# Transformer block with retention, gated convolution and product-key expert layer

A Trainium2 kernel in raw Bass, and a series of changes to it. Each change is traced through the code, then its result is given.

The kernel runs retention, a convolution branch and a product-key expert layer on five engine programs that share hand-placed SBUF bytes and are ordered only by semaphores. Weights are loaded by SP, split into high and low parts by ACT and Pool, and multiplied by PE in three products. For the expert layer, 128 tiles of `peer_uT` pass through four `tile_raw` slots, with ACT, Pool, PE and SP counting them in `tile_high`, `tile_low`, `tile_used` and `tile_loaded`. Meanwhile DVE selects the top 16 keys per head, and Pool gathers expert rows for the last token block into two buffers of three slots, tracked by `g_loaded` and `g_free`. ACT applies one Exp between tile steps, after `exp_in` reports that DVE has finished selecting.

## The inputs

The reference program's inputs, by name, type and shape:

~~~text
x: float32 [1, 512, 1024]
c: float32 [1, 1024]
positions: int32 [1, 512]
w_ada: float32 [1, 1024, 6144]
b_ada: float32 [1, 6144]
norm_mix_gain: float32 [1, 1024]
w_in: float32 [1, 1024, 7168]
ret_gn_gain: float32 [1, 1024]
w_dw: float32 [1, 31, 1, 1024]
b_dw: float32 [1, 1024]
conv_ln_gain: float32 [1, 1024]
conv_ln_bias: float32 [1, 1024]
w_pw2: float32 [1, 1024, 1024]
w_out: float32 [1, 1024, 1024]
norm_ffn_gain: float32 [1, 1024]
w_peer_q: float32 [1, 1024, 2048]
peer_subkeys1: float32 [1, 128, 128]
peer_subkeys2: float32 [1, 128, 128]
peer_u: float32 [1, 16384, 1024]
peer_v: float32 [1, 16384, 1024]
final_norm_gain: float32 [1024]
~~~

## The kernel

This version passes the check below. Parts that the changes do not touch are left out, as marked.

~~~python
from contextlib import ExitStack
import numpy as np
import concourse.bass as bass
from concourse import mybir
ALU = mybir.AluOpType
ACT = mybir.ActivationFunctionType
F32 = mybir.dt.float32
F32R = mybir.dt.float32r
U32 = mybir.dt.uint32
I32 = mybir.dt.int32
AX_X = mybir.AxisListType.X
P = 128
KB = 1024
EPS = 1e-6
ROPE_BASE = 10000.0
RET_HEADS = 4
PEER_HEADS = 8
TOPK = 16
TURN_1 = 6.28125
TURN_2 = 0.00193500518798828125
TURN_3 = float(2 * np.pi - TURN_1 - TURN_2)
ROUND_MAGIC = float(3 << 22)
SIN_LIMIT = 3.1415925
VERY_LOW = -3.0e38
def shape_tables():
# ... lines 26 to 31 left out
    cols = [causal.reshape(P, -1), full.reshape(P, -1), np.eye(P),
            np.tile(inv_freq, (P, 1)), np.tile(np.arange(P), (P, 1))]
    return np.concatenate(cols, axis=1).astype(np.float32)
def wait_apart(eng, sem, count, holding):
    count = count if isinstance(count, int) else eng.to_reg(count)
    eng.wait_ge(holding, 1)
    eng.wait_ge(sem, count)
class Steps:
    def __init__(self, eng, sem):
        self.eng, self.sem, self.n, self.var, self.per = eng, sem, 0, None, 0
    def inc(self, instruction):
        instruction.then_inc(self.sem, 1)
        self.n += 1
    def wait(self):
        self.eng.wait_ge(self.sem, self.n if self.var is None else self.var * self.per + self.n)
    def wait_apart(self):
        if self.var is None:
            self.wait()
        else:
            wait_apart(self.eng, self.sem, self.var * self.per + self.n, self.sem)
    def do(self, instruction):
        self.inc(instruction)
        self.wait()
    def loop(self, var, per):
        self.var, self.per, self.start = var, per, self.n
    def end(self, rounds):
        assert self.n == self.start + self.per, (self.n - self.start, self.per)
        self.n, self.var = self.start + self.per * rounds, None
def block_program(nc, x, c, positions, w_ada, b_ada, norm_mix_gain, w_in, ret_gn_gain, w_dw, b_dw,
                  conv_ln_gain, conv_ln_bias, w_pw2, w_out, norm_ffn_gain, w_peer_q, peer_subkeys1,
                  peer_subkeys2, peer_u, peer_uT, peer_v, final_norm_gain, tables, out):
    T, D = x.shape[1], x.shape[2]
    NB = T // P
    KD = D // P
    HU = KD // 2
    NC = 512
    TAPS = w_dw.shape[1]
    PAD = TAPS - 1
    TAPS_FIRST = 10
    NKEYS, DHALF = peer_subkeys1.shape[1], peer_subkeys1.shape[2]
    DKEY = 2 * DHALF
    DV = D // RET_HEADS
    QKV = 2 * RET_HEADS * P
    TILES = peer_uT.shape[0]
    ND = NB - 1
    TD = ND * P
    GT = 8
    GROUPS = TD // GT
    GB = P // GT
    TB = 20
    PIECES = 8
    RAW = 4
    W_TILE = 64
    NPAIR = PEER_HEADS * TOPK
    NG = 3
    G_BODY = NPAIR // NG
    G_REST = NPAIR - NG * G_BODY
    EARLY = 2 * PEER_HEADS
    HEAD_TILES = W_TILE // PEER_HEADS
    U_USES = (G_BODY // 2 + 1, G_BODY // 2)
    assert NB == 4 and KD == 8 and DHALF == P and NKEYS == P and DV == 2 * P and PEER_HEADS * TOPK == P and TILES == NKEYS
    with ExitStack() as ctx:
        def sem(name):
            return ctx.enter_context(nc.semaphore(name))
        def at(name, shape, offset, dt=F32):
            return nc.alloc_sbuf_tensor_at(name, shape, dt, offset=16 * KB + 512 + offset)[:]
        R = [i * 16 * KB for i in range(7)] + [113 * KB, 129 * KB]
        W = 145 * KB
# ... lines 100 to 126 left out
        w_raw = at("w_raw", [P, 2, HU, NC], W)
        w_hi = at("w_hi", [P, 2, HU, NC], W + 16 * KB, F32R)
        w_lo = at("w_lo", [P, 2, HU, NC], W + 32 * KB, F32R)
        tile_raw = [at(f"tile_raw{n}", [P, KD, P], R[3] + 4 * n * KB) for n in range(2)]
        tile_raw += [at(f"tile_raw{n}", [P, KD, T], R[n - 2])[:, :, TD:T] for n in range(2, RAW)]
        def by_k(tile):
            return tile.rearrange("p (k e) -> p k e", k=KD)
        tile_hi = at("tile_hi", [P, 2, D], W + 32 * KB, F32R)
        gathered = [at(f"gathered{n}", [P, D], o) for n, o in enumerate(
            (R[3] + 8 * KB, W + 52 * KB, W + 48 * KB, W + 28 * KB, W + 40 * KB, W + 44 * KB))]
        scores = at("scores", [P, 2 * PEER_HEADS, T], R[4])
        stage = at("stage", [P, NKEYS, P], R[4])
        acts_in, routes_in = (at(n, [P, RAW, TD], R[4] + 6 * i * KB) for i, n in enumerate(("acts_in", "routes_in")))
        weighted = at("weighted", [P, 2, TD], R[4] + 12 * KB)
        wt_hi, wt_lo = (at(n, [P, 2, TD], R[4] + (16 + 4 * i) * KB, F32R) for i, n in enumerate(("wt_hi", "wt_lo")))
        out_buf = at("out_buf", [P, NB, D], R[4] + 24 * KB)
        yacc = at("yacc", [P, D], R[4] + 40 * KB)
        pairs = at("pairs", [P, 3, NB, P], R[8])
        pairsT = at("pairsT", [P, 3, TD], R[8] + 6 * KB)
# ... lines 146 to 155 left out
        onehot = at("onehot", [P, 2, NB * TOPK, TOPK], R[6] + 8 * KB)
        def placer(start, end):
            state = [start]
            def place(name, shape, dt=F32):
                t = at(name, shape, state[0], dt)
                state[0] += (int(np.prod(shape[1:])) * 4 + 31) // 32 * 32
                assert state[0] <= end, (name, state[0])
                return t
            return place
# ... lines 165 to 167 left out
        NT = 2 * RET_HEADS * P + P + P // 2 + P
# ... lines 169 to 175 left out
        NS = NB * RET_HEADS
# ... lines 177 to 192 left out
        HP = RET_HEADS * P
# ... lines 194 to 198 left out
        acts_dram = nc.dram_tensor("acts_dram", [TILES, P, TD], F32, kind="Internal").ap()
        routes_dram = nc.dram_tensor("routes_dram", [TILES, P, TD], F32, kind="Internal").ap()
        ps = ctx.enter_context(nc.psum_tensor("ps", [P, 8, NC], F32))
# ... lines 202 to 241 left out
        JOB = {name: n for n, name in enumerate(jobs)}
        def job_bank(*job):
            return ps[:, 4 + JOB[job] % 4, :]
        def job_may_start(pe, *job):
            if JOB[job] >= 4:
                pe.wait_ge(job_free[JOB[job] % 4], JOB[job] // 4)
        def job_is_ready(eng, *job):
            eng.wait_ge(job_ready, JOB[job] + 1)
        def job_freed(*job):
            return job_free[JOB[job] % 4]
        def job_is_read(eng, *job):
            eng.wait_ge(job_free[JOB[job] % 4], JOB[job] // 4 + 1)
        GLU_COL = QKV + 2 * D
        N_GLU, N_TOK = 2 * D // NC, (w_in.shape[2] - 2 * D) // NC
        N_LOW = GLU_COL // NC
        PW = 1 + N_GLU + N_TOK
        WO = PW + D // NC
        WQ = WO + D // NC
        N_WQ = w_peer_q.shape[2] // NC
        N_CH = WQ + N_WQ
        GATE_R = 1 + N_GLU + N_LOW
        GATE_C = GATE_R + D // NC
# ... lines 264 to 266 left out
        def bank_is_read(eng, ch, i):
            eng.wait_ge(bank_free[i], ch + 1)
        block = ctx.enter_context(nc.Block())
        @block.sync
        def _(sp):
            def weight_unit(view, col, unit, half, first=False):
                if not first:
                    sp.wait_ge(w_low, unit - 1)
                sp.dma_start(w_raw[:, half], view[:, HU * half:HU * half + HU, bass.ds(col, NC)]).then_inc(w_loaded[half], 16)
            def ada_unit(a):
                part, j = divmod(a, KD)
                if a >= 2:
                    sp.wait_ge(ada_used, a - 1)
                sp.dma_start(ada_w[:, a % 2], w_ada_v[:, j, part * 2 * D:(part + 1) * 2 * D]).then_inc(ada_in[a % 2], 16)
            sp.dma_start(cond, c.rearrange("a (p j) -> p (a j)", j=KD)).then_inc(c_in, 16)
            for a in range(KD):
                ada_unit(a)
# ... lines 284 to 292 left out
            with sp.Fori(0, N_TOK - N_LOW) as ch:
                for half in range(2):
                    weight_unit(w_in_v, ch * NC + (GLU_COL + 2 * D), ch * 2 + (2 * (N_GLU + N_LOW) + half), half)
            for n, view in enumerate((w_pw_v, w_out_v)):
                for ch in range(D // NC):
                    for half in range(2):
                        weight_unit(view, ch * NC, 2 * (N_GLU + N_TOK + 2 * n + ch) + half, half)
                if n == 0:
                    job_is_ready(sp, "ret", RET_HEADS - 1, 1)
                    sp.dma_start(x1, x[0].rearrange("(b p) d -> p b d", p=P)).then_inc(x_again, 16)
            with sp.Fori(0, N_WQ) as ch:
                for half in range(2):
                    weight_unit(w_q_v, ch * NC, ch * 2 + (2 * (WQ - 1) + half), half)
            def load_tile(table, tile, raw, n, first=False):
                if not first:
                    sp.wait_ge(tile_low, n - (RAW - 1))
                sp.dma_start(tile_raw[raw], table[tile]).then_inc(tile_loaded[raw], 16)
            def write_acts(n, slot):
                sp.wait_ge(acts_ready, n + 1)
                sp.dma_start(acts_dram[n], acts[:, slot]).then_inc(acts_written[slot], 16)
            job_is_ready(sp, "h2T", 2 * NB - 1)
            for raw in range(2):
                load_tile(peer_uT, raw, raw, raw, first=True)
            sp.wait_ge(scores_ready, 4 * (N_WQ - 1) + 1)
            for raw in range(2, RAW):
                load_tile(peer_uT, raw, raw, raw, first=True)
            with sp.Fori(0, TILES // RAW - 1) as four:
                for j in range(RAW):
                    load_tile(peer_uT, four * RAW + (RAW + j), j, four * RAW + (RAW + j))
                    write_acts(four * RAW + j, j % 2)
            v_view = peer_v[0].rearrange("(t p) (k e) -> t p k e", p=P, k=KD)
            def load_weighted(four, j, first=False):
                m = four * RAW + j
                if not first:
                    sp.wait_ge(wt_ready, m - (RAW - 1))
                sp.dma_start(acts_in[:, j], acts_dram[m]).then_inc(weighted_in[j], 16)
                sp.dma_start(routes_in[:, j], routes_dram[m]).then_inc(weighted_in[j], 16)
            for j in range(RAW):
                load_tile(v_view, j, j, TILES + j)
                write_acts(TILES - RAW + j, j % 2)
            sp.wait_ge(stage_written, 16 * PIECES * ND)
            for j in range(RAW):
                sp.wait_ge(acts_written[j % 2], (j // 2 + 1) * 16)
                load_weighted(0, j, first=True)
            for slot in range(2):
                sp.wait_ge(acts_written[slot], 16 * TILES // 2)
            sp.wait_ge(dots_done, 1)
            sp.dma_start(row, final_norm_gain.partition_broadcast(P)).then_inc(row_in, 16)
            with sp.Fori(1, TILES // RAW) as four:
                for j in range(RAW):
                    load_weighted(four, j)
                    load_tile(v_view, four * RAW + j, j, four * RAW + (TILES + j))
            out_v = out[0].rearrange("(b p) d -> p b d", p=P)
            for b in range(NB):
                sp.wait_ge(out_ready, b + 1)
                sp.dma_start(out_v[:, b], out_buf[:, b]).then_inc(out_written, 16)
            sp.wait_ge(out_written, 16 * NB)
        @block.gpsimd
        def _(pool):
            pool.memset(ada_acc1, 0.0).then_inc(zeroed, 1)
# ... lines 353 to 356 left out
            def low_part(u, half):
                pool.wait_ge(w_high, u + 1)
                pool.tensor_tensor(w_lo[:, half], w_raw[:, half], w_hi[:, half].bitcast(F32),
                                   ALU.subtract).then_inc(w_low, 1)
# ... lines 361 to 379 left out
            with pool.Fori(WQ, N_CH - 1) as ch:
                for half in range(2):
                    low_part(ch * 2 + half, half)
            def tile_low_part(n, raw):
                pool.wait_ge(tile_high, n + 1)
                pool.tensor_tensor(by_k(tile_lo[:, raw % 2]), tile_raw[raw], by_k(tile_hi[:, raw % 2].bitcast(F32)),
                                   ALU.subtract).then_inc(tile_low, 1)
            def gather(table, slot, index, free):
                if free is not None:
                    wait_apart(pool, g_free[slot], free, glu_zero)
                pool.indirect_dma_start(out=gathered[slot], out_offset=None, in_=table,
                                        in_offset=bass.IndirectOffsetOnAxis(ap=index, axis=0)
                                        ).then_inc(g_loaded[slot], 16)
            def u_round(r, buf, use, tile, raw, slots=NG, first=False):
                for slot in range(slots if not first else 0):
                    wait_apart(pool, g_loaded[buf * NG + slot], use * 16, glu_zero)
                pool.tensor_copy(expert_u[:, buf, 0:slots], experts[:, bass.ds(r * NG, slots)]).then_inc(index_copied, 1)
                early = first and buf == 0
                if not early:
                    tile_low_part(tile, raw)
                wait_apart(pool, index_copied, r + 1, glu_zero)
                for slot in range(slots):
                    if slot == 1 and not early:
                        tile_low_part(tile + 1, raw + 1)
                    gather(peer_u[0], buf * NG + slot, expert_u[:, buf, slot:slot + 1], None if first else use)
                if early:
                    tile_low_part(tile, raw)
                    tile_low_part(tile + 1, raw + 1)
            def head_tiles(h, first=False):
                rounds_at = 0 if first else 2
                for j in range(0, HEAD_TILES, 2):
                    tile = h * HEAD_TILES + j
                    if j == rounds_at:
                        wait_apart(pool, heads_found, h + 1, glu_zero)
                    if 0 <= j - rounds_at < 4:
                        buf = (j - rounds_at) // 2
                        u_round(h * 2 + buf, buf, h, tile, j % RAW, first=first)
                    else:
                        tile_low_part(tile, j % RAW)
                        tile_low_part(tile + 1, j % RAW + 1)
# ... lines 420 to 425 left out
            LAST = W_TILE + 2 * (G_BODY - EARLY)
            u_round(G_BODY, 0, G_BODY // 2, LAST, 0, slots=G_REST)
            for n in range(LAST + 2, TILES):
                tile_low_part(n, n % RAW)
            def v_round(r, buf, two, tile, raw):
                for slot in range(2):
                    wait_apart(pool, g_loaded[buf * NG + slot], two * 16 + U_USES[buf] * 16, glu_zero)
                pool.tensor_copy(expert_v[:, buf], experts[:, bass.ds(r * 2, 2)]).then_inc(index_copied, 1)
                for slot in range(2):
                    tile_low_part(tile + slot, raw + slot)
                    if slot == 0:
                        wait_apart(pool, index_copied, r + (G_BODY + 2), glu_zero)
                    gather(peer_v[0], buf * NG + slot, expert_v[:, buf, slot:slot + 1], two + U_USES[buf])
# ... lines 439 to 443 left out
        def _(act):
# ... lines 445 to 449 left out
            act.dma_start(pos_i, positions[0].rearrange("(b p) -> p b", p=P),
                          allow_slow_non_contiguous=True).then_inc(pos_in, 16)
            act.wait_ge(zeroed, 3)
            act.dma_start(ada_acc1[0:1, :], b_ada[:, 0:2 * D]).then_inc(b_ada_in, 16)
            act.dma_start(ada_acc2[0:1, :], b_ada[:, 2 * D:6 * D]).then_inc(b_ada_in, 16)
            act.dma_start(cols[0:TAPS, :], w_dw[0, :, 0, :]).then_inc(cols_in, 16)
            for n, v in enumerate((b_dw, conv_ln_gain, conv_ln_bias)):
                act.dma_start(cols[TAPS + n:TAPS + n + 1, :], v).then_inc(cols_in, 16)
            act.wait_ge(c_in, 16)
            act.activation(cond, cond, ACT.Silu).then_inc(silu_c, 1)
            act.wait_ge(x_loaded, 16)
            for b in range(NB):
# ... lines 462 to 464 left out
            for i in range(2):
                job_is_ready(act, "cols", i)
                act.activation(colsT[:, 4 * i:4 * i + 4, :],
                               job_bank("cols", i).rearrange("p (a b) -> p a b", a=4)[:, :, 0:TAPS + 3],
                               ACT.Copy).then_inc(job_freed("cols", i), 1)
            job_is_ready(act, "sub", 0)
            act.activation(skT.rearrange("p a b -> p (a b)"), job_bank("sub", 0)[:, 0:2 * P],
                           ACT.Copy).then_inc(job_freed("sub", 0), 1)
            def square_root(n, dst, src):
                act.wait_ge(var_ready, n)
                act.activation(dst, src, ACT.Sqrt).then_inc(std_ready, 1)
            square_root(1, n_s[:, 0:NB], n_v[:, 0:NB])
            for i in range(2):
                act.wait_ge(bank_ready, i + 1)
                act.activation(shift1[:, i * NC:(i + 1) * NC], ps[:, i], ACT.Copy).then_inc(bank_free[i], 1)
            def transposed_high(kind, dst):
                for n in range(2 * NB):
                    b, half = divmod(n, 2)
                    job_is_ready(act, kind, n)
                    act.activation(dst[:, HU * half:HU * half + HU, b * P:(b + 1) * P],
                                   job_bank(kind, n).rearrange("p (a b) -> p a b", a=HU),
                                   ACT.Copy).then_inc(high_ready, 1)
            def weight_high(ch, half, first=False):
                act.wait_ge(w_loaded[half], 16 * ch)
                if half == 0 and not first:
                    act.wait_ge(half_done, ch - 1)
                if half == 1 and not first:
                    act.wait_ge(bank_ready, 4 * ch)
                act.activation(w_hi[:, half], w_raw[:, half], ACT.Copy).then_inc(w_high, 1)
            transposed_high("hT", hT_hi)
            weight_high(1, 0, first=True)
            weight_high(1, 1, first=True)
            for ch in range(1, PW):
                weight_high(ch + 1, 0)
                k = ch - 1 - N_GLU
                for i in range(4):
# ... lines 501 to 520 left out
                    if branch and ch > GATE_R:
                        bank_is_read(act, ch - 1, i)
                    act.activation(dst, ps[:, i], func).then_inc(gate_written if branch else bank_free[i], 1)
                weight_high(ch + 1, 1)
                if ch == PW - 2:
                    act.wait_ge(gain_applied, NB)
                    for t in range(KD):
                        act.wait_ge(centered, t + 1)
                        if t >= 2:
                            act.wait_ge(conv_done, t - 1)
                        act.activation(squares[:, t % 2], conv[:, t], ACT.Square).then_inc(squared, 1)
                if ch == N_GLU:
                    for i in range(2 * NB):
                        job_is_ready(act, "ada", i)
                        act.activation(mod[:, i // 2, i % 2 * NC:i % 2 * NC + NC], job_bank("ada", i),
                                       ACT.Copy).then_inc(job_freed("ada", i), 1)
                    act.wait_ge(row_used, 1)
                    act.dma_start(row, ret_gn_gain[0].partition_broadcast(P)).then_inc(row_in, 16)
# ... lines 539 to 542 left out
            for n in range(2 * NB):
                b, half = divmod(n, 2)
                job_is_ready(act, "rot", n)
                act.activation((kT if half else qT)[:, :, b * P:(b + 1) * P],
                               job_bank("rot", n).rearrange("p (a b) -> p a b", a=RET_HEADS),
                               ACT.Copy).then_inc(job_freed("rot", n), 1)
            for h in range(RET_HEADS):
                for g in range(NB // 2):
                    job_is_ready(act, "ret", h, g)
                    act.activation(retn[:, 2 * g:2 * g + 2, h * DV:(h + 1) * DV],
                                   job_bank("ret", h, g).rearrange("p (a b) -> p a b", a=2),
                                   ACT.Copy).then_inc(job_freed("ret", h, g), 1)
                for t in range(h * KD // RET_HEADS, (h + 1) * KD // RET_HEADS):
                    act.wait_ge(y_ready, KD)
                    act.activation(conv[:, t], conv[:, t], ACT.Silu, bias=colsT[:, t, TAPS + 2:TAPS + 3],
                                   scale=colsT[:, t, TAPS + 1:TAPS + 2]).then_inc(y_silu, 1)
                    act.wait_ge(y_silu, t + 1)
                    act.activation(hT_hi[:, t], conv[:, t], ACT.Copy).then_inc(y_high, 1)
            square_root(3, n_s, n_v)
            weight_high(PW + 1, 0)
            weight_high(PW + 1, 1)
            act.wait_ge(gain_applied, NB)
            job_is_ready(act, "var", 0)
            act.dma_start(row, norm_ffn_gain[0].partition_broadcast(P)).then_inc(row_in, 16)
            weight_high(WO, 0)
            weight_high(WO, 1)
            transposed_high("mT", hT_hi)
# ... lines 570 to 577 left out
            transposed_high("h2T", hT_hi)
            def query_copy(c, first=False):
                for i in range(4):
                    act.wait_ge(bank_ready, c * 4 + (4 * WQ + i + 1))
                    if not first:
                        act.wait_ge(scores_ready, c * 4)
                    act.activation(queryT[:, i], ps[:, i], ACT.Copy).then_inc(bank_free[i], 1)
            def score_copy(c):
                for i in range(4):
                    act.wait_ge(scores_ready, c * 4 + (i + 1))
                    act.activation(scores[:, bass.ds(c * 4 + i, 1), :].rearrange("p o t -> p (o t)"), ps[:, 4 + i],
                                   ACT.Copy).then_inc(scores_copied, 1)
            weight_high(WQ + 1, 0)
            query_copy(0, first=True)
# ... lines 592 to 602 left out
            score_copy(N_WQ - 2)
            def tile_split(n, raw, use):
                act.wait_ge(tile_loaded[raw], use * 16 + 16)
                if not isinstance(n, int) or n >= 2:
                    act.wait_ge(tile_used, n - 1)
                act.activation(by_k(tile_hi[:, raw % 2]), tile_raw[raw], ACT.Copy).then_inc(tile_high, 1)
            def expert_gelu(n, slot, first=False):
                act.wait_ge(tile_used, n + 1)
                if not first:
                    act.wait_ge(acts_written[slot], (n - slot) * 8)
                act.activation(acts[:, slot], ps[:, 4 + slot, 0:TD], ACT.Gelu_apprx_tanh).then_inc(acts_ready, 1)
            def split_ahead(four, j):
                tile_split(four * RAW + (j + 2), (j + 2) % RAW, four + (j + 2) // RAW)
            def tile_step(four, j, first=False):
                split_ahead(four, j)
                expert_gelu(four * RAW + j, j % 2, first)
            def stage_routes(g, slot, at_token):
                act.wait_ge(routes_ready, g + 1)
                for q in range(2):
                    dst = stage[:, :, bass.ds(at_token + q * GT // 2, GT // 2)]
                    ins = act.activation(dst, ps[:, 2 * slot + q].rearrange("p (t k) -> p k t", k=NKEYS), ACT.Copy)
                ins.then_inc(routes_staged, 1)
            for n in range(2):
                tile_split(n, n, 0)
            score_copy(N_WQ - 1)
            for j in range(RAW):
                tile_step(0, j, first=j < 2)
            with act.Fori(1, W_TILE // RAW - 1) as four:
                for j in range(RAW):
                    tile_step(four, j)
            act.wait_ge(exp_in, 1)
            weights = pairs[:, WT].rearrange("p b n -> p (b n)")
            act.activation(weights, weights, ACT.Exp).then_inc(exp_ready, 1)
            for j in range(RAW):
                tile_step(W_TILE // RAW - 1, j)
            def routes_block(b, first=False):
                with act.Fori(0, GB // RAW) as i:
                    for j in range(RAW):
                        tile_step(i + b * (TB // RAW) + W_TILE // RAW, j)
                        if j == 0 and not first:
                            act.wait_ge(stage_written, b * (16 * PIECES))
                        stage_routes(b * GB + i * RAW + j, j % 2, i * (RAW * GT) + j * GT)
                act.wait_ge(routes_staged, b * GB + GB)
                with act.Fori(GB // RAW, TB // RAW) as i:
                    for j in range(RAW):
                        tile_step(i + b * (TB // RAW) + W_TILE // RAW, j)
                        for q in range(PIECES // (TB - GB)):
                            keys = bass.ds(i * (RAW * NKEYS // (TB - GB)) + (j - GB) * NKEYS // (TB - GB)
                                           + q * NKEYS // PIECES, NKEYS // PIECES)
                            act.dma_start(routes_dram[keys, :, bass.ds(b * P, P)].rearrange("a p t -> p a t"),
                                          stage[:, keys]).then_inc(stage_written, 16)
# ... lines 654 to 659 left out
            def weighted_split(m, slot):
                act.wait_ge(wt_ready, m + 1)
                act.activation(wt_hi[:, slot], weighted[:, slot], ACT.Copy).then_inc(wt_high, 1)
            for slot in range(2):
                weighted_split(slot, slot)
# ... lines 665 to 679 left out
            def product3(dst, stat_, moving, start, stop):
                (sh, sl), (mh, ml) = stat_, moving
                pe.matmul(dst, sh, mh, start=start, stop=False)
                pe.matmul(dst, sh, ml, start=False, stop=False)
                return pe.matmul(dst, sl, mh, start=False, stop=stop)
            def both(hi, lo, *index):
                return hi[index], lo[index]
# ... lines 687 to 702 left out
            def transposes(job, sources):
                job_may_start(pe, *job)
                for n, src in enumerate(sources):
                    mm = pe.transpose(job_bank(*job)[:, n * P:(n + 1) * P], src, ident)
                mm.then_inc(job_ready, 1)
            def token_transposes(kind, src, ready):
                for n in range(2 * NB):
                    b, half = divmod(n, 2)
                    ready(b, half)
                    transposes((kind, n), [src[:, b, (HU * half + k) * P:(HU * half + k + 1) * P] for k in range(HU)])
# ... lines 713 to 806 left out
            def routes_group(g, slot, first=False):
                pe.wait_ge(hot_ready, g + 1)
                if not first:
                    pe.wait_ge(routes_staged, g - 1)
                for t in range(GT):
                    mm = pe.matmul(ps[:, 2 * slot + t * 2 // GT, t % (GT // 2) * P:(t % (GT // 2) + 1) * P],
                                   hot[:, slot, t, 0], hot[:, slot, t, 1], start=True, stop=True)
                mm.then_inc(routes_ready, 1)
# ... lines 815 to 824 left out
            def routes_block(b, first=False):
                if first:
                    for slot in range(2):
                        expert_tile(W_TILE + slot, slot)
                        routes_group(slot, slot, first=True)
                with pe.Fori(1 if first else 0, GB // 2) as i:
                    for slot in range(2):
                        expert_tile(b * TB + i * 2 + (W_TILE + slot), slot)
                        routes_group(b * GB + i * 2 + slot, slot)
                with pe.Fori(GB // 2, TB // 2) as i:
                    for slot in range(2):
                        expert_tile(b * TB + i * 2 + (W_TILE + slot), slot)
# ... lines 837 to 862 left out
        def _(dve):
            st = Steps(dve, dve_steps)
            def root_reciprocal(n, v, s, y, t):
                dve.wait_ge(std_ready, n)
                st.do(dve.reciprocal(y, s))
                st.do(dve.tensor_tensor(t, v, y, ALU.mult))
                st.do(dve.tensor_tensor(t, t, y, ALU.mult))
                st.do(dve.tensor_scalar(t, t, -0.5, 1.5, ALU.mult, ALU.add))
                st.do(dve.tensor_tensor(y, y, t, ALU.mult))
            def token_variance(n):
                dve.wait_ge(sumsq, n * NB)
                dve.tensor_scalar(n_v[:, 0:NB], n_s[:, 0:NB], 1.0 / D, EPS, ALU.mult, ALU.add).then_inc(var_ready, 1)
                dve.wait_ge(var_ready, {1: 1, 2: 4, 3: 5}[n])
            def transposed_low(kind, dst_hi, dst_lo, before):
                for n in range(2 * NB):
                    b, half = divmod(n, 2)
                    dve.wait_ge(high_ready, before + n + 1)
                    part = (slice(None), slice(HU * half, HU * half + HU), slice(b * P, (b + 1) * P))
                    dve.tensor_tensor(dst_lo[part], job_bank(kind, n).rearrange("p (a b) -> p a b", a=HU),
                                      dst_hi[part].bitcast(F32), ALU.subtract).then_inc(job_freed(kind, n), 1)
            dve.wait_ge(silu_c, 1)
            dve.wait_ge(b_ada_in, 32)
            def ada_sum(a, acc):
                j = a % KD
                dve.wait_ge(ada_in[a % 2], 16 * (a // 2 + 1))
                dve.scalar_tensor_tensor(out=acc, in0=ada_w[:, a % 2], scalar=cond[:, j:j + 1], in1=acc,
                                         op0=ALU.mult, op1=ALU.add).then_inc(ada_used, 1)
                dve.wait_ge(ada_used, a + 1)
# ... lines 891 to 932 left out
            def conv_taps(first, end):
                with dve.Fori(first, end) as tap:
                    for t in range(KD):
                        dve.wait_ge(conv_steps, tap * KD + (t + 1 - KD))
                        dve.scalar_tensor_tensor(out=conv[:, t], in0=glu[:, t, bass.ds(tap, T)],
                                                 scalar=colsT[:, t, bass.ds(tap, 1)], in1=conv[:, t],
                                                 op0=ALU.mult, op1=ALU.add).then_inc(conv_steps, 1)
# ... lines 940 to 991 left out
            for t in range(KD):
                dve.wait_ge(y_high, t + 1)
                dve.tensor_tensor(hT_lo[:, t], conv[:, t], hT_hi[:, t].bitcast(F32), ALU.subtract).then_inc(y_low, 1)
            for n in range(NS):
                b, h = divmod(n, RET_HEADS)
# ... lines 997 to 1001 left out
            st.wait()
            dve.tensor_scalar(n_v, mv[:, :, 1], EPS, None, ALU.add).then_inc(var_ready, 1)
            dve.wait_ge(var_ready, 3)
            root_reciprocal(3, n_v, n_s, n_y, n_t)
# ... lines 1006 to 1016 left out
            dve.scalar_tensor_tensor(out=mod[:, SCALE2], in0=mod[:, SCALE2], scalar=1.0, in1=row,
                                     op0=ALU.add, op1=ALU.mult).then_inc(row_used, 1)
            st.wait()
            for ch in range(PW, WO):
                for b in range(NB):
# ... lines 1022 to 1024 left out
                    bank_is_read(dve, ch, b)
                    dve.tensor_tensor(conv_gate[part], conv_gate[part], retn[part], ALU.add).then_inc(merged, 1)
            transposed_low("mT", hT_hi, hT_lo, 2 * NB)
            dve.wait_ge(x_again, 16)
            for ch in range(WO, WQ):
                for b in range(NB):
# ... lines 1031 to 1033 left out
                    bank_is_read(dve, ch, b)
                    dve.tensor_tensor(x1[:, b, half], x1[:, b, half], retn[:, b, half], ALU.add).then_inc(x1_ready, 1)
            token_variance(2)
            root_reciprocal(4, n_v[:, 0:NB], n_s[:, 0:NB], n_y[:, 0:NB], n_t[:, 0:NB])
            dve.wait_ge(row_used, 2)
            for b in range(NB):
                st.do(dve.scalar_tensor_tensor(out=h2[:, b], in0=x1[:, b], scalar=n_y[:, b:b + 1], in1=mod[:, SCALE2],
                                               op0=ALU.mult, op1=ALU.mult))
                dve.tensor_tensor(h2[:, b], h2[:, b], mod[:, SHIFT2], ALU.add).then_inc(tokens_ready, 1)
            dve.wait_ge(tokens_ready, 2 * NB)
            transposed_low("h2T", hT_hi, hT_lo, 4 * NB)
            grid = [P, NB, TOPK, TOPK]
            def each(op):
                for half in range(2):
                    for b in range(NB):
                        op(half, b)
            def topk(h):
                wait_apart(dve, scores_copied, h * 2 + 2, sumsq)
                st.inc(dve.tensor_copy(work.rearrange("p a b n -> p a (b n)"), scores[:, bass.ds(h * 2, 2), :]))
                st.wait_apart()
                each(lambda a, b: st.inc(dve.max(vals[:, a, b, 0:8], work[:, a, b])))
                st.wait_apart()
                each(lambda a, b: st.inc(dve.max_index(idx_u[:, a, b, 0:8], vals[:, a, b, 0:8], work[:, a, b])))
                each(lambda a, b: st.inc(dve.match_replace(work[:, a, b], vals[:, a, b, 0:8], work[:, a, b], VERY_LOW)))
                st.wait_apart()
                each(lambda a, b: st.inc(dve.max(vals[:, a, b, 8:16], work[:, a, b])))
                st.wait_apart()
                each(lambda a, b: st.inc(dve.max_index(idx_u[:, a, b, 8:16], vals[:, a, b, 8:16], work[:, a, b])))
                st.inc(dve.tensor_tensor(cand.rearrange("p b (i j) -> p b i j", i=TOPK),
                                         vals[:, 0].unsqueeze(3).broadcast_to(grid),
                                         vals[:, 1].unsqueeze(2).broadcast_to(grid), ALU.add))
                st.wait_apart()
                for b in range(NB):
                    st.inc(dve.max(top[:, b, 0:8], cand[:, b]))
                st.wait_apart()
                for b in range(NB):
                    st.inc(dve.max_index(pos_u[:, b, 0:8], top[:, b, 0:8], cand[:, b]))
                for b in range(NB):
                    st.inc(dve.match_replace(cand[:, b], top[:, b, 0:8], cand[:, b], VERY_LOW))
                st.wait_apart()
                for b in range(NB):
                    st.inc(dve.max(top[:, b, 8:16], cand[:, b]))
                st.wait_apart()
                for b in range(NB):
                    st.inc(dve.max_index(pos_u[:, b, 8:16], top[:, b, 8:16], cand[:, b]))
                st.inc(dve.tensor_tensor(pairs[:, WT, :, bass.ds(h * TOPK, TOPK)], top,
                                         top[:, :, 0:1].broadcast_to([P, NB, TOPK]), ALU.subtract))
                st.inc(dve.tensor_copy(idx_f, idx_u))
                st.wait()
                st.inc(dve.tensor_scalar(pick_u[:, 0], pos_u, 4, None, ALU.logical_shift_right))
                st.do(dve.tensor_scalar(pick_u[:, 1], pos_u, TOPK - 1, None, ALU.bitwise_and))
                st.do(dve.tensor_copy(pick_f, pick_u))
                flat = [P, NB * TOPK, TOPK]
                for a in range(2):
                    st.inc(dve.tensor_tensor(onehot[:, a], iota[:, 0:TOPK].unsqueeze(1).broadcast_to(flat),
                                             pick_f[:, a].rearrange("p b k -> p (b k)").unsqueeze(2).broadcast_to(flat),
                                             ALU.is_equal))
                st.wait()
                for a in range(2):
                    picked = onehot[:, a].rearrange("p (b k) i -> p b k i", b=NB)
                    st.inc(dve.tensor_tensor(picked, picked, idx_f[:, a].unsqueeze(2).broadcast_to(grid), ALU.mult))
                st.wait_apart()
                for a, key in ((0, K1), (1, K2)):
                    st.inc(dve.tensor_reduce(pairs[:, key, :, bass.ds(h * TOPK, TOPK)],
                                             onehot[:, a].rearrange("p (b k) i -> p b k i", b=NB), AX_X, ALU.add))
                st.wait()
                k1, k2 = (pairs[:, key, ND, bass.ds(h * TOPK, TOPK)] for key in (K1, K2))
                dve.scalar_tensor_tensor(out=experts[:, bass.ds(h * TOPK, TOPK)], in0=k1, scalar=float(NKEYS), in1=k2,
                                         op0=ALU.mult, op1=ALU.add).then_inc(heads_found, 1)
            def row_dots(r, buf, use, slots=NG):
                for slot in range(slots):
                    n = buf * NG + slot
                    dve.wait_ge(g_loaded[n], use * 16 + 16)
                    dve.tensor_tensor_reduce(gathered[n], gathered[n], h2[:, ND], 1.0, 0.0, ALU.mult, ALU.add,
                                             dots_now[:, slot:slot + 1]).then_inc(g_free[n], 1)
                for slot in range(slots):
                    wait_apart(dve, g_free[buf * NG + slot], use + 1, sumsq)
                st.do(dve.tensor_copy(dots[:, bass.ds(r * NG, slots)], dots_now[:, 0:slots]))
            TOPK_STEPS = 1 + 5 * 2 * NB + 1 + 5 * NB + 2 + 3 + 2 + 2 + 2
            topk(0)
            topk(1)
            for buf in range(2):
                row_dots(buf, buf, 0)
            with dve.Fori(2, PEER_HEADS) as h:
                st.loop(h - 2, TOPK_STEPS + 2)
                topk(h)
                for buf in range(2):
                    row_dots(h * 2 + (buf - 2), buf, h - 1)
            st.end(PEER_HEADS - 2)
            st.wait()
            dve.engine_nop().then_inc(exp_in, 1)
            dve.wait_ge(exp_ready, 1)
            by_head = pairs[:, WT].rearrange("p b (h k) -> p (b h) k", k=TOPK)
            st.do(dve.tensor_reduce(pair_sum, by_head, AX_X, ALU.add))
            st.do(dve.reciprocal(pair_sum, pair_sum))
            dve.tensor_tensor(by_head, by_head, pair_sum.unsqueeze(2).broadcast_to([P, NB * PEER_HEADS, TOPK]),
                              ALU.mult).then_inc(pairs_ready, 1)
            for buf in range(2):
                row_dots(EARLY - 2 + buf, buf, EARLY // 2 - 1)
# ... lines 1133 to 1135 left out
            st.wait()
            def hot_group(g, slot, first=False):
                if not first:
                    dve.wait_ge(routes_ready, g - 1)
# ... lines 1140 to 1150 left out
            def hot_pair(p):
                wait_apart(dve, hot_ready, p * 2, sumsq)
                st.do(dve.tensor_copy(hot_cols, pairsT[:, :, bass.ds(p * (2 * GT), 2 * GT)]))
                for slot in range(2):
                    hot_group(p * 2 + slot, slot)
            PAIRS_B = GB // 2
# ... lines 1157 to 1182 left out
            dve.engine_nop().then_inc(dots_done, 1)
            def weigh(m, raw, use, first=False):
                dve.wait_ge(weighted_in[raw], use * 32 + 32)
                if not first:
                    dve.wait_ge(wt_low, m - 1)
                dve.tensor_tensor(weighted[:, raw % 2], acts_in[:, raw], routes_in[:, raw],
                                  ALU.mult).then_inc(wt_ready, 1)
            def weighted_low(m, slot):
                dve.wait_ge(wt_high, m + 1)
                dve.tensor_tensor(wt_lo[:, slot], weighted[:, slot], wt_hi[:, slot].bitcast(F32),
                                  ALU.subtract).then_inc(wt_low, 1)
# ... lines 1194 to 1200 left out
            def add_row(four, j):
                buf, n = j // 2, j // 2 * NG + j % 2
                dve.wait_ge(g_loaded[n], four * 16 + (U_USES[buf] + 1) * 16)
                last = (j - 1) % RAW
                dve.wait_ge(g_free[last // 2 * NG + last % 2], four + (U_USES[last // 2] + (j > 0)))
                dve.scalar_tensor_tensor(out=yacc, in0=gathered[n], scalar=coef[:, bass.ds(four * RAW + j, 1)],
                                         in1=yacc, op0=ALU.mult, op1=ALU.add).then_inc(g_free[n], 1)
# ... lines 1208 to 1240 left out
_INS = ["x", "c", "positions", "w_ada", "b_ada", "norm_mix_gain", "w_in", "ret_gn_gain", "w_dw", "b_dw",
        "conv_ln_gain", "conv_ln_bias", "w_pw2", "w_out", "norm_ffn_gain", "w_peer_q", "peer_subkeys1",
        "peer_subkeys2", "peer_u", "peer_v", "final_norm_gain"]
def kernel(**inputs):
# ... lines 1245 to 1251 left out
    args = {name: nc.dram_tensor(f"in_{name}", a.shape, mybir.dt.from_np(a.dtype), kind="ExternalInput").ap()
            for name, a in arrays.items()}
    out = nc.dram_tensor("out_block", arrays["x"].shape, F32, kind="ExternalOutput").ap()
# ... lines 1255 to 1258 left out
~~~

## The check

Each version is built for the chip and then run in the instruction-level simulator with its race detector on. The run must end, and the outputs must be finite and agree with the reference within bounds. A version can fail by a data race (a PSUM bank conflict among them), a semaphore race, a deadlock, NaN or inf, wrong values, a read of memory that it has not written, or a refusal by the build. The simulator fills memory that was never written with NaN and refuses most reads of bytes that still belong to an earlier tile.

## Change 1, to the kernel above

~~~diff
--- before.py
+++ after.py
@@ -553,7 +553,7 @@
                                    job_bank("ret", h, g).rearrange("p (a b) -> p a b", a=2),
                                    ACT.Copy).then_inc(job_freed("ret", h, g), 1)
                 for t in range(h * KD // RET_HEADS, (h + 1) * KD // RET_HEADS):
-                    act.wait_ge(y_ready, KD)
+                    act.wait_ge(y_ready, t + 1)
                     act.activation(conv[:, t], conv[:, t], ACT.Silu, bias=colsT[:, t, TAPS + 2:TAPS + 3],
                                    scale=colsT[:, t, TAPS + 1:TAPS + 2]).then_inc(y_silu, 1)
                     act.wait_ge(y_silu, t + 1)
@@ -627,7 +627,7 @@
             score_copy(N_WQ - 1)
             for j in range(RAW):
                 tile_step(0, j, first=j < 2)
-            with act.Fori(1, W_TILE // RAW - 1) as four:
+            with act.Fori(1, W_TILE // RAW) as four:
                 for j in range(RAW):
                     tile_step(four, j)
             act.wait_ge(exp_in, 1)
~~~

The change makes each ACT Silu wait for `y_ready` at `t + 1` instead of `KD`, and extends the `tile_step` loop before the Exp by one round. Two things are to be checked: whether the `x1` load, gated by the last "ret" job, stays ordered after the accesses that `y_ready` covers, and whether `tile_step` runs exactly once for each tile of `peer_uT`.

Eight "ret" jobs share four banks, so when the last is ready ACT has copied at least those of heads 0 and 1. Head 1's copies follow head 0's Silus, which waited for 8 counts of `y_ready` and now wait for 1 and 2. The `x1` load inherits at least two counts that way. The bytes of `x1` and the writers behind `y_ready` are not printed; the second place decides without them.

`W_TILE // RAW` is 16, so the loop now runs `four` from 1 to 15. Behind the Exp, `tile_step(W_TILE // RAW - 1, j)` still runs round 15 again. The repeat begins with `tile_split(62, 2, 15)`, which waits for `tile_loaded[2]` at 15 × 16 + 16 = 256, reached in the first pass.

That first pass also let Pool bring `tile_low` to 63 and brought `acts_ready` to 62, so SP is free to load tile 66 into `tile_raw[2]`, the 17th load of that slot. The repeated activation reads those bytes with no wait for that load. Its surplus `tile_high` and `acts_ready` counts only come after this read.

Verdict: it fails with a data race.

Result: the version failed with a data race.

~~~text
RaceCondition: Single-core race (core 0)
READ(tile_raw2_88) without proper synchronization with prior op WRITE(tile_raw2_88) that updates tile_loaded2 to 272, but this READ only waited on tile_loaded2 >= 256. The prior op is SDMA packets on HWDGE queue of SP (qSPDynamicHW) engines 0,1,2,3,4,5,6,7,8,9,10,11,12,13,14,15 (#198 on engine 0).
Prior Instruction I-359 :  SP DMACopy out=[dt.float32@tile_raw2_88_set+384:[[4096, 128], [512, 8], [1, 128]], R64[SP_bcreg0_lo:SP_bcreg0_hi]] in=[dt.float32@in_peer_uT_set:R[SP_tmp_357][[128, 1024], [1, 1], [1, 128]], R64[SP_bcreg0_lo:SP_bcreg0_hi]] queue=qSPDynamicHW mode=Copy oob_is_err=True cce_op=AluOpType.bypass single_packet=False ant_dge_precooked=False  update:S[tile_loaded2]+=16
[cut]
~~~

## Change 2, to the kernel above

~~~diff
--- before.py
+++ after.py
@@ -406,7 +406,7 @@
                     tile_low_part(tile, raw)
                     tile_low_part(tile + 1, raw + 1)
             def head_tiles(h, first=False):
-                rounds_at = 0 if first else 2
+                rounds_at = 0 if first else HEAD_TILES - 4
                 for j in range(0, HEAD_TILES, 2):
                     tile = h * HEAD_TILES + j
                     if j == rounds_at:
@@ -1112,14 +1112,14 @@
             TOPK_STEPS = 1 + 5 * 2 * NB + 1 + 5 * NB + 2 + 3 + 2 + 2 + 2
             topk(0)
             topk(1)
-            for buf in range(2):
-                row_dots(buf, buf, 0)
+            row_dots(0, 0, 0)
             with dve.Fori(2, PEER_HEADS) as h:
                 st.loop(h - 2, TOPK_STEPS + 2)
                 topk(h)
-                for buf in range(2):
-                    row_dots(h * 2 + (buf - 2), buf, h - 1)
+                row_dots(h * 2 - 3, 1, h - 2)
+                row_dots(h * 2 - 2, 0, h - 1)
             st.end(PEER_HEADS - 2)
+            row_dots(EARLY - 3, 1, EARLY // 2 - 2)
             st.wait()
             dve.engine_nop().then_inc(exp_in, 1)
             dve.wait_ge(exp_ready, 1)
~~~

The change starts Pool's gather rounds at tile `HEAD_TILES - 4` of each later head and defers DVE's `row_dots` for buffer 1 by one head. Two things are to be checked: whether Pool's `g_free` waits for buffer 1 form no cycle with DVE's waits on `g_loaded`, and whether every `row_dots` call, including the one after the loop, pairs its round with the right buffer and use.

Pool's gather of head h into buffer 1 waits for `g_free` at h, supplied by `row_dots` of round 2h − 1. That call stands in DVE's iteration h + 1, behind `topk(h + 1)`, and needs the `g_loaded` counts of Pool's head h − 1. The calls before it also need nothing newer than head h − 1. `topk` needs `scores_copied`, complete before ACT's first `tile_step`. For head 7 the call behind the loop plays this part, ahead of `exp_in`. ACT splits through tile 61 before it waits for `exp_in`. Head 6's gathers end with tile 55, and tiles 56 to 59 carry no gather, so ACT gets there. None of these waits needs a later tile of Pool.

`row_dots(0, 0, 0)` takes round 0. Iterations 2 to 7 take rounds 1 to 11 odd in buffer 1 with uses 0 to 5, and rounds 2 to 12 even in buffer 0 with uses 1 to 6. The call behind the loop takes round 13, use 6, and the later pair takes 14 and 15, use 7. These match Pool's round `h * 2 + buf` with use `h`, and two calls per trip keep `TOPK_STEPS + 2`.

Verdict: it passes the check.

Result: the version passed the check.

## Change 3, to the kernel above

~~~diff
--- before.py
+++ after.py
@@ -406,7 +406,7 @@
                     tile_low_part(tile, raw)
                     tile_low_part(tile + 1, raw + 1)
             def head_tiles(h, first=False):
-                rounds_at = 0 if first else 2
+                rounds_at = 0 if first else HEAD_TILES - 4
                 for j in range(0, HEAD_TILES, 2):
                     tile = h * HEAD_TILES + j
                     if j == rounds_at:
~~~

The change starts Pool's two gather rounds of every head but the first at tile `HEAD_TILES - 4` instead of tile 2. Two things are to be checked: whether `head_tiles` still runs both `u_round` calls and each `tile_low_part` once per head, in order, and whether the last head's rounds leave no cycle among `heads_found`, `g_free`, `tile_high` and `exp_in`.

`HEAD_TILES` is 64 / 8 = 8, so `rounds_at` is 4 for later heads and `j` takes 0, 2, 4 and 6. At 0 and 2 the difference `j - rounds_at` is negative, and the `else` branch runs two `tile_low_part` calls each. At 4 and 6 it is 0 and 2, giving `u_round` with buffers 0 and 1, each of which runs its two tiles. The wait for `heads_found` stands at `j` = 4, ahead of both. All eight tiles run once, in order, with slot `j % RAW`.

In head 7 the rounds cover tiles 60 to 63. ACT waits for `exp_in` after splitting through tile 61 and after the Gelu of tile 59, which needs Pool through tile 59 and thus no gather of head 7. DVE posts `exp_in` after rounds 12 and 13, which head 6 gathered by tile 55. The same rounds bring `g_free` to 7 for head 7, and `topk(7)` brings `heads_found` to 8. Buffer 1 of head 7 needs the split of tile 62, which ACT makes after the Exp; only rounds 14 and 15, behind `exp_ready`, consume head 7's rows. The chain has no circle.

Verdict: it passes the check.

Result: the version passed the check.

## Change 4, on top of change 2

~~~diff
--- before.py
+++ after.py
@@ -406,7 +406,7 @@
                     tile_low_part(tile, raw)
                     tile_low_part(tile + 1, raw + 1)
             def head_tiles(h, first=False):
-                rounds_at = 0 if first else HEAD_TILES - 4
+                rounds_at = 0 if first else 2
                 for j in range(0, HEAD_TILES, 2):
                     tile = h * HEAD_TILES + j
                     if j == rounds_at:
~~~

The change returns the start of Pool's gather rounds in each later head to tile 2, while DVE's `row_dots` for buffer 1 stays one head behind. Two things are to be checked: whether Pool's `g_free` wait for buffer 1 can always be met without a tile that Pool has yet to process, and whether ACT can reach its `exp_in` wait while the last head's gathers are pending.

With `rounds_at` = 2, head h gathers into buffer 0 at tile 8h + 2 and into buffer 1 at tile 8h + 4. The latter waits for `g_free` at h, which `row_dots` of round 2h − 1 posts after `topk(h + 1)`, or behind the loop for h = 7. That call reads rows gathered by head h − 1, and every `row_dots` before it reads rows no newer. `topk` waits for `scores_copied`, which ACT completes before its first `tile_step`. None of this needs a tile that Pool has still to process, so the wait is met.

ACT waits for `exp_in` after the Gelu of tile 59, which needs Pool's low parts through tile 59. In head 7 the round of buffer 0 runs tiles 58 and 59. Its gather of slot 0 between them needs `heads_found` at 8 and `g_free` at 7, from `topk(7)` and round 12 in DVE's last trip. Buffer 1 starts only at tile 60. DVE meanwhile runs round 13 on head 6's rows, gathered during tiles 52 and 53, and posts `exp_in` without any row of head 7. ACT reaches its wait, and the wait is answered.

Verdict: it passes the check.

Result: the version passed the check.
